# A change to a kernel

A Trainium2 kernel in Tile. Each change is traced through the code before it is run; then its result is given, and at the end why.

## The inputs

From the reference program:

~~~python
D_MODEL = 1024
BATCH = 1
SEQ = 512
DEPTH = 2
DEC_BATCH = 8
DEC_SEQ = 1
PAST_LEN = 1024
PAGE_SIZE = 128
RET_HEADS = 4
RET_DK = 64
RET_DV = 128
RET_CHUNK = 128
ATT_HEADS = 4
KV_HEADS = 2
HEAD_DIM = 64
WINDOW = 128
ATT_BLOCK = 128
CONV_CH = 256
CONV_K = 31
FFN_DIM = 2816
EPS = 1e-6
NEG_INF = -1e30
SPLITS = (RET_HEADS * RET_DK, RET_HEADS * RET_DK, RET_HEADS * RET_DV, RET_HEADS * RET_DV,
          ATT_HEADS * HEAD_DIM, KV_HEADS * HEAD_DIM, KV_HEADS * HEAD_DIM, 2 * CONV_CH)
IN_DIM = sum(SPLITS)
MIX_DIM = RET_HEADS * RET_DV + ATT_HEADS * HEAD_DIM + CONV_CH
kernel_name = 'hymba_style_retention_swa_conformer_step'
_drawn_inputs = setup_inputs
def setup_inputs(seed: int = 0) -> dict:
    key = jax.random.key(seed)
    ks = iter(jax.random.split(key, 32))
    f32 = jnp.float32
    def nrm(shape, scale):
        return jax.random.normal(next(ks), shape, f32) * scale
    def gain(shape):
        return 1.0 + nrm(shape, 0.1)
    swa_buf = min(WINDOW, PAST_LEN)
    return {
        'x_prompt': nrm((BATCH, SEQ, D_MODEL), 1.0),
        'x_sample': nrm((DEC_BATCH, DEC_SEQ, D_MODEL), 1.0),
        'state_ret': nrm((DEPTH, DEC_BATCH, RET_HEADS, RET_DK, RET_DV), 0.5),
        'cache_k_win': nrm((DEPTH, DEC_BATCH, swa_buf, KV_HEADS, HEAD_DIM), 1.0),
        'cache_v_win': nrm((DEPTH, DEC_BATCH, swa_buf, KV_HEADS, HEAD_DIM), 1.0),
        'state_conv': nrm((DEPTH, DEC_BATCH, CONV_K - 1, CONV_CH), 0.5),
        'ffn1_norm': gain((DEPTH, D_MODEL)),
        'ffn1_wg': nrm((DEPTH, D_MODEL, FFN_DIM), D_MODEL ** -0.5),
        'ffn1_wu': nrm((DEPTH, D_MODEL, FFN_DIM), D_MODEL ** -0.5),
        'ffn1_wd': nrm((DEPTH, FFN_DIM, D_MODEL), FFN_DIM ** -0.5),
        'mix_norm': gain((DEPTH, D_MODEL)),
        'w_in': nrm((DEPTH, D_MODEL, IN_DIM), D_MODEL ** -0.5),
        'ret_norm_g': gain((DEPTH, RET_HEADS, RET_DV)),
        'q_norm_g': gain((DEPTH, HEAD_DIM)),
        'k_norm_g': gain((DEPTH, HEAD_DIM)),
        'sinks': nrm((DEPTH, ATT_HEADS), 0.5),
        'conv_w': nrm((DEPTH, CONV_K, CONV_CH), CONV_K ** -0.5),
        'conv_b': nrm((DEPTH, CONV_CH), 0.02),
        'conv_ln_g': gain((DEPTH, CONV_CH)),
        'conv_ln_b': nrm((DEPTH, CONV_CH), 0.02),
        'conv_pw': nrm((DEPTH, CONV_CH, CONV_CH), CONV_CH ** -0.5),
        'w_out': nrm((DEPTH, MIX_DIM, D_MODEL), MIX_DIM ** -0.5),
        'ffn2_norm': gain((DEPTH, D_MODEL)),
        'ffn2_wg': nrm((DEPTH, D_MODEL, FFN_DIM), D_MODEL ** -0.5),
        'ffn2_wu': nrm((DEPTH, D_MODEL, FFN_DIM), D_MODEL ** -0.5),
        'ffn2_wd': nrm((DEPTH, FFN_DIM, D_MODEL), FFN_DIM ** -0.5),
    }
def setup_inputs(seed=0):
    import zlib
    import numpy as np
    out = dict(_drawn_inputs(seed))
    spreads = {}
    factors = {'q_norm_g': 3.873, 'sinks': 8.0, 'conv_b': 3.648, 'conv_ln_b': 7.222}
    for name, (base, spread) in spreads.items():
        noise = np.random.default_rng([zlib.crc32(name.encode()), seed]).standard_normal(out[name].shape)
        drawn = base * np.exp(spread * noise) if base else spread * noise
        out[name] = __import__('jax').numpy.asarray(drawn.astype(out[name].dtype))
    for name, factor in factors.items():
        out[name] = (out[name] * factor).astype(out[name].dtype)
    return out
~~~

## The kernel

This version passes the check below. Parts that the changes do not touch are left out, as marked.

~~~python
import math
from contextlib import ExitStack
import numpy as np
import concourse.bass as bass
import concourse.tile as tile
from concourse import mybir
from concourse._compat import with_exitstack
F32 = mybir.dt.float32
F32R = mybir.dt.float32r
AF = mybir.ActivationFunctionType
ALU = mybir.AluOpType
AX = mybir.AxisListType
DEPTH, D, SEQ, NB = 2, 1024, 512, 8
KD = D // 128
NT = SEQ + NB
HN = NT // 2
FFN = 2816
NF = FFN // 128
NG = 2
GF = NF // NG
CK = 31
EPS = 1e-6
UNIT = 2 * NT
CT = 8
LNEXP, SILU = "natural_log_exp_and_others", "silu_and_others"
P_OFF, P_COLS = {}, 0
# ... lines 27 to 32 left out
C_OFF, C_COLS = {}, 0
# ... lines 34 to 39 left out
def shape_constants():
    c = np.zeros((128, C_COLS), np.float64)
    def put(name, a):
        a = np.asarray(a, np.float64)
        a = a.reshape(a.shape[0], -1)
        c[: a.shape[0], C_OFF[name] : C_OFF[name] + a.shape[1]] = a
# ... lines 46 to 48 left out
    p = np.arange(128)
    put("ident", np.eye(128))
    j, i = p[:, None, None], p[None, None, :]
    put("decT", np.where(i >= j, 0.125 * np.exp(-lg[None, :, None] * (j + 1)), 0.0))
    head = 2 * np.arange(2)[None, :] + (p // 64)[:, None]
    put("qdec", np.exp(lg[head][:, :, None] * (i + 1)))
    put("kdec", 0.125 * np.exp(lg[None, :] * (127 - p[:, None])))
    put("cd", np.exp(lg[head] * 128))
    put("gs", np.exp(lg[head]))
    dist = p[:, None, None] + 128 - np.arange(256)[None, None, :]
    put("bias", np.where((dist >= 0) & (dist < 128), -slope[None, :, None] * dist, -1e30))
    r = np.arange(32)
    put("bias32", -slope[r // 8][:, None] * (127 - p[None, :]))
    put("diag32", (r % 8)[:, None] == np.arange(8)[None, :])
    put("pmask", np.broadcast_to(np.arange(8)[None, :, None] == (r % 8)[None, None, :], (128, 8, 32)))
    put("blk64", ((p // 64)[:, None] == (p // 64)[None, :]) / 64.0)
    return c.astype(np.float32)
INPROJ = (
    "CA0", "CG0", "CA1", "CG1", "AQ0", "AQ1", "AK0", "AV0", "RV0", "RV1", "RV2", "RV3",
    "RK0", "RK1", "RQ0", "RQ1", "RG0", "RG1", "RG2", "RG3",
)
OUT_A, OUT_B = ("A0", "A1"), ("R0", "R1", "R2", "R3", "C0", "C1")
@with_exitstack
def step_kernel(ctx: ExitStack, tc: tile.TileContext, io: dict):
    nc = tc.nc
    def pool(name, bufs, **kw):
        return ctx.enter_context(tc.tile_pool(name=name, bufs=bufs, **kw))
    const = pool("const", 1)
    wraw = pool("wraw", 3)
    wspl = pool("wspl", 3)
    units = pool("units", 20)
    work = pool("work", 6)
    small = pool("small", 1)
    psum = pool("psum", 4, space=bass.MemoryType.PSUM)
    dram = pool("dram", 2, space=bass.MemoryType.DRAM)
    x = const.tile([128, KD, NT], F32, name="x")
    xh = const.tile([128, KD, NT], F32R, name="xh")
    xl = const.tile([128, KD, NT], F32R, name="xl")
    acc = const.tile([128, NT], F32, name="acc")
    R = const.tile([128, NT], F32, name="R")
    Rd = const.tile([128, 2, NT], F32, name="Rd")
    par = const.tile([128, DEPTH, P_COLS], F32, name="par")
    cc = const.tile([128, C_COLS], F32, name="cc")
    epst = const.tile([128, 1], F32, name="epst")
    ones = {}
    def cst(name, *shape):
        n = int(np.prod(shape))
        a = cc[:, C_OFF[name] : C_OFF[name] + n]
        if len(shape) == 2:
            a = a.rearrange("p (a b) -> p a b", a=shape[0])
        return a
    def prm(l, name, i=0, n=1):
        o = P_OFF[name] + i
        return par[:, l, o : o + n]
    ident = cst("ident", 128)
    def v2(t):
        return t.rearrange("p (a b) -> p a b", a=2)
    def unit(dt=F32):
        return units.tile([128, UNIT], dt, tag="m", name="m")
    def wt(name, n=NT, dt=F32, bufs=None):
        return work.tile([128, n], dt, tag="t", name=name)
    def ptile():
        return psum.tile([128, 2, 512], F32, tag="o", name="o")
    NCH = io["w"].shape[0]
    raw, spl, at, pending = {}, {}, [0], []
    def ensure_load(i):
        if i < NCH and i not in raw:
            t = wraw.tile([128, CT * 128], F32, tag="w", name="w")
            nc.sync.dma_start(t, io["w"][i])
            raw[i] = t
    def split_hi(i):
        if i < NCH and i not in spl:
            ensure_load(i)
            t, raw[i] = raw[i], None
            h = wspl.tile([128, CT * 128], F32R, tag="wh", name="wh")
            lo = wspl.tile([128, CT * 128], F32R, tag="wl", name="wl")
            nc.scalar.copy(h, t)
            spl[i] = (h, lo)
            pending.append((h, lo, t))
    def split_lo():
        while pending:
            h, lo, t = pending.pop(0)
            nc.vector.tensor_sub(lo, t, h.bitcast(F32))
    def next_tile(ahead=True):
        i, c = divmod(at[0], CT)
        if c == 0 and ahead:
            for j in (i, i + 1, i + 2):
                split_hi(j)
            split_lo()
            ensure_load(i + 3)
            ensure_load(i + 4)
        at[0] += 1
        s = slice(c * 128, (c + 1) * 128)
        return spl[i][0][:, s], spl[i][1][:, s]
    def mm3(o, w, vh, vl, first, last):
        for i, (a, b) in enumerate(((w[0], vl), (w[0], vh), (w[1], vh))):
            for s in range(2):
                nc.tensor.matmul(
                    o[:, s, :HN], lhsT=a, rhs=b[:, s * HN : (s + 1) * HN],
                    start=first and i == 0, stop=last and i == 2,
                )
    act = [None]
    def table(name):
        if act[0] != name:
            nc.scalar.preload_act_table_set(name)
            act[0] = name
    def split(h, lo, src):
        nc.scalar.copy(h, src)
        nc.vector.tensor_sub(lo, src, h.bitcast(F32))
    def colsum(o, w, parts):
        for i, v in enumerate(parts):
            for s in range(2):
                nc.tensor.matmul(
                    o[:, s, :HN], lhsT=w, rhs=v[:, s * HN : (s + 1) * HN],
                    start=i == 0, stop=i == len(parts) - 1,
                )
    def rsqrt(out, o, fill=None, n=0):
        m = o[:, :, :HN]
        y0, t = wt("y0"), wt("nt")
        table(LNEXP)
        nc.scalar.activation(v2(y0), m, AF.Ln, bias=epst)
        nc.scalar.activation(y0, y0, AF.Exp, scale=-0.5)
        nc.scalar.activation(t, y0, AF.Square, scale=math.sqrt(0.5))
        if fill:
            fill(n)
        nc.vector.scalar_tensor_tensor(v2(t), m, epst[:, :1], v2(t), op0=ALU.add, op1=ALU.mult)
        nc.vector.scalar_tensor_tensor(out, t, 1.5, y0, op0=ALU.subtract, op1=ALU.mult, reverse0=True)
    def prep(l, gain, k):
        g = prm(l, gain, k)
        nc.scalar.activation(xh[:, k], x[:, k], AF.Copy, scale=g)
        nc.vector.scalar_tensor_tensor(
            xl[:, k], x[:, k], g, xh[:, k].bitcast(F32), op0=ALU.mult, op1=ALU.subtract
        )
        if k == 0:
            nc.scalar.activation(acc, x[:, k], AF.Square)
        else:
            s = wt("sq")
            nc.scalar.activation(s, x[:, k], AF.Square)
            nc.vector.tensor_add(acc, acc, s)
    def norm():
        ah, al = wt("ah", dt=F32R), wt("al", dt=F32R)
        split(ah, al, acc)
        o = ptile()
        colsum(o, ones[1024], (ah, al))
        rsqrt(R, o)
# ... lines 194 to 222 left out
    def mix(l, after):
        cq = []
        def fill(n):
            split_lo()
            for _ in range(min(n, len(cq))):
                cq.pop(0)()
        def two(t):
            return t[:, :UNIT].rearrange("p (c t) -> p c t", c=2)
        conv = {}
        def conv_setup(c):
            u = unit()
            ub = u[:, : 30 + SEQ]
            us = u[:, 30 + SEQ : 30 + SEQ + NB * CK].rearrange("p (b t) -> p b t", b=NB)
            nc.gpsimd.memset(ub[:, :30], 0.0)
            nc.gpsimd.dma_start(us[:, :, :30], io["s_conv"][l, c])
            conv["u", c] = ub, us
        def conv_a(c, o):
            if c == 0:
                conv["y"] = two(unit())
            conv_setup(c)
            a = wt("ca")
            nc.vector.scalar_tensor_tensor(v2(a), o[:, :, :HN], 0.5, v2(R), op0=ALU.mult, op1=ALU.mult)
            conv["a", c] = a
        def conv_g(c, o):
            g = wt("cg")
            ub, us = conv["u", c]
            a = conv.pop(("a", c))
            nc.vector.tensor_mul(v2(g), o[:, :, :HN], v2(R))
            table(SILU)
            nc.scalar.activation(g, g, AF.Tanh, scale=0.5)
            nc.vector.scalar_tensor_tensor(ub[:, 30:], g[:, :SEQ], 1.0, a[:, :SEQ], op0=ALU.add, op1=ALU.mult)
            nc.vector.scalar_tensor_tensor(us[:, :, 30], g[:, SEQ:], 1.0, a[:, SEQ:], op0=ALU.add, op1=ALU.mult)
            nc.gpsimd.dma_start(io["o_convp"][l, c], ub[:, SEQ:])
            nc.gpsimd.dma_start(io["o_convs"][l, c], us[:, :, 1:])
        def conv_tap(c, j):
            w = prm(l, "conv_w", c * CK + j)
            ub, y = conv["u", c][0], conv["y"][:, c, :SEQ]
            if j == 0:
                nc.vector.tensor_scalar(y, ub[:, :SEQ], w, prm(l, "conv_b", c), op0=ALU.mult, op1=ALU.add)
            else:
                nc.vector.scalar_tensor_tensor(y, ub[:, j : j + SEQ], w, y, op0=ALU.mult, op1=ALU.add)
        def conv_sample(c):
            t = wt("cs")[:, : NB * CK].rearrange("p (b t) -> p b t", b=NB)
            w = prm(l, "conv_w", c * CK, CK).unsqueeze(1).to_broadcast([128, NB, CK])
            y = conv["y"][:, c, SEQ:]
            nc.vector.tensor_mul(t, conv["u", c][1], w)
            nc.vector.reduce_sum(y, t, axis=AX.X)
            nc.vector.tensor_scalar(y, y, prm(l, "conv_b", c), None, op0=ALU.add)
        def conv_mean():
            y = conv["y"]
            conv["hl"] = hi, lo = two(unit(F32R)), two(unit(F32R))
            split(hi, lo, y)
            o = ptile()
            colsum(o, ones[256], [hi[:, 0], hi[:, 1], lo[:, 0], lo[:, 1]])
            yc = conv["yc"] = two(unit())
            for c in range(2):
                nc.vector.tensor_sub(v2(yc[:, c]), v2(y[:, c]), o[:, :, :HN])
            nc.scalar.activation(y, yc, AF.Square)
            split(hi, lo, y)
        def conv_norm():
            y, yc = conv["y"], conv["yc"]
            hi, lo = conv["hl"]
# ... lines 285 to 288 left out
            for c in range(2):
                nc.vector.tensor_mul(y[:, c], yc[:, c], r)
                table(SILU)
                nc.scalar.activation(
                    y[:, c], y[:, c], AF.Silu, scale=prm(l, "ln_g", c), bias=prm(l, "ln_b", c)
                )
                split(hi[:, c], lo[:, c], y[:, c])
        def conv_out():
            hi, lo = conv["hl"]
            conv["o"] = two(unit(F32R)), two(unit(F32R))
            for m in range(2):
                o = ptile()
                for k in range(2):
                    s = slice(k * 256 + m * 128, k * 256 + m * 128 + 128)
                    mm3(o, (pw[0][:, s], pw[1][:, s]), hi[:, k], lo[:, k], k == 0, k == 1)
                h_, l_ = (t[:, m] for t in conv["o"])
                nc.scalar.copy(v2(h_), o[:, :, :HN])
                nc.vector.tensor_sub(v2(l_), o[:, :, :HN], v2(h_).bitcast(F32))
        att = {}
        def att_setup():
            att["q"] = two(unit())
            kz = att["k"] = two(unit())
            for v in range(2):
                nc.gpsimd.memset(kz[64 * (1 - v) : 64 * (2 - v), v], 0.0)
            knew = att["knew"] = unit()[:, :1024].rearrange("p (b j) -> p b j", b=NB)
            vnew = att["vnew"] = unit()[:, :1024].rearrange("p (b j) -> p b j", b=NB)
            nc.gpsimd.dma_start(knew[:, :, :127], io["c_k"][l][:, :, 1:])
            nc.gpsimd.dma_start(vnew[:127], io["c_v"][l][:, 1:].rearrange("b j c -> j b c"))
            att["v"] = unit()[:, :NT]
            m = att["m"] = unit()
            att["vtk"] = m[:, :512].rearrange("p (c d) -> p c d", c=4)
            nc.gpsimd.memset(m[:, 512:768], 0.0)
            att["o"] = two(unit(F32R)), two(unit(F32R))
        def att_norm(name, o):
            a = wt("az")
            nc.vector.tensor_mul(v2(a), o[:, :, :HN], v2(R))
            s, h_, l_ = wt("asq"), wt("ah", dt=F32R), wt("al", dt=F32R)
            nc.scalar.activation(s, a, AF.Square)
            split(h_, l_, s)
            def rest():
                o = ptile()
                colsum(o, ones[64], (h_, l_))
                r = wt("ar")
                rsqrt(r, o, fill)
                if name == "AK0":
                    for v in range(2):
                        s = slice(64 * v, 64 * v + 64)
                        kz = att["k"][s, v]
                        nc.vector.scalar_tensor_tensor(
                            kz, a[s], prm(l, "k_g")[s], r[s], op0=ALU.mult, op1=ALU.mult
                        )
                        nc.scalar.copy(att["knew"][s, :, 127], kz[:, SEQ:])
                        nc.gpsimd.dma_start(io["o_kp"][l, s], kz[:, SEQ - 128 : SEQ])
                    nc.gpsimd.dma_start(io["o_ks"][l], att["knew"])
                else:
                    q = att["q"][:, int(name[2])]
                    nc.vector.scalar_tensor_tensor(q, a, qg8[:, l : l + 1], r, op0=ALU.mult, op1=ALU.mult)
            att[name] = rest
        def att_v(o):
            av = att["v"]
            nc.vector.tensor_mul(v2(av), o[:, :, :HN], v2(R))
            nc.gpsimd.dma_start(io["o_vp"][l], av[:, SEQ - 128 : SEQ])
            def rest():
                o = ptile()
                for c in range(4):
                    nc.tensor.transpose(o[:, 0, c * 128 : (c + 1) * 128], av[:, c * 128 : (c + 1) * 128], ident)
                nc.tensor.transpose(o[:NB, 1, :128], av[:, SEQ:], ident)
                nc.scalar.copy(att["vtk"].rearrange("p c d -> p (c d)"), o[:, 0])
                vs = small.tile([NB, 128], F32, tag="vs", name="vs")
                nc.scalar.copy(vs, o[:NB, 1, :128])
                nc.gpsimd.dma_start(att["vnew"][127:128], vs)
                nc.gpsimd.dma_start(io["o_vs"][l].rearrange("b j c -> j b c"), att["vnew"])
            att["AV0"] = rest
        def att_scores(n):
            nk = 128 if n == 0 else 256
            k0 = 0 if n == 0 else (n - 1) * 128
            P = unit()[:, : 4 * nk].rearrange("p (h s) -> p h s", h=4)
            att["P", n] = P
            st = small.tile([128, 16], F32, tag="st", name="st")
            mx, ng, den, es = (st[:, 4 * i : 4 * i + 4] for i in range(4))
            sk = prm(l, "sinks", 0, 4)
            o = ptile()
            sc = o.rearrange("p a (b s) -> p (a b) s", b=2)
            for h in range(4):
                v, g = h // 2, h % 2
                nc.tensor.matmul(
                    sc[:, h, :nk], lhsT=att["q"][:, g, n * 128 : (n + 1) * 128], rhs=att["k"][:, v, k0 : k0 + nk],
                    start=True, stop=True,
                )
            nc.vector.tensor_add(P, sc[:, :, :nk], cst("bias", 4, 256)[:, :, 256 - nk :])
            nc.vector.reduce_max(mx, P, axis=AX.X)
            nc.vector.tensor_max(mx, mx, sk)
# ... lines 381 to 391 left out
        def att_turn(n):
            nh = 1 if n == 0 else 2
            P, PT = att.pop(("P", n)), unit()
            att["PT", n] = PT
            o = ptile()
            for h in range(4):
                for s in range(nh):
                    i = h * nh + s
                    nc.tensor.transpose(
                        o[:, i // 4, (i % 4) * 128 : (i % 4 + 1) * 128], P[:, h, s * 128 : (s + 1) * 128], ident
                    )
            nc.scalar.copy(PT[:, : 512 * nh], o.rearrange("p a b -> p (a b)")[:, : 512 * nh])
        def att_values(n):
            nh = 1 if n == 0 else 2
            c0 = max(n - 1, 0)
            PT = att.pop(("PT", n))
            o = ptile()
            for g in range(2):
                for v in range(2):
                    for s in range(nh):
                        i = (2 * v + g) * nh + s
                        nc.tensor.matmul(
                            o[64 * v : 64 * v + 64, 0, g * 128 : (g + 1) * 128],
                            lhsT=att["vtk"][:, c0 + s, 64 * v : 64 * v + 64], rhs=PT[:, i * 128 : (i + 1) * 128],
                            start=s == 0, stop=s == nh - 1,
                        )
            h_, l_ = (t[:, :, n * 128 : (n + 1) * 128] for t in att["o"])
            src = o[:, 0, :256].rearrange("p (g t) -> p g t", g=2)
            nc.scalar.copy(h_, src)
            nc.vector.tensor_sub(l_, src, h_.bitcast(F32))
        def att_sample_q():
            qsm = att["m"][:, 512:768]
            for h in range(4):
                v, g = h // 2, h % 2
                s = slice(64 * v, 64 * v + 64)
                nc.scalar.copy(qsm[s, h * 8 : h * 8 + 232 : 33], att["q"][s, g, SEQ:])
        def att_sample_scores():
            st = small.tile([32, 8], F32, tag="st32", name="st32")
            mx, ng, den, es = (st[:, i : i + 1] for i in range(4))
            p32 = att["p32"] = small.tile([32, 128], F32, tag="p32", name="p32")
            qsm = att["m"][:, 512:768]
            o = ptile()
            for b in range(NB):
                nc.tensor.matmul(
                    o[:32, 0, :128], lhsT=qsm[:, b * 32 : (b + 1) * 32], rhs=att["knew"][:, b],
                    start=b == 0, stop=b == NB - 1,
                )
            nc.vector.tensor_add(p32, o[:32, 0, :128], cst("bias32", 128)[:32])
            nc.vector.reduce_max(mx, p32, axis=AX.X)
            sk = prm(l, "sink32")[:32]
# ... lines 442 to 448 left out
            nc.vector.tensor_scalar(p32, p32, den, None, op0=ALU.mult)
        def att_sample_turn():
            ptm = att["m"][:, 768:1024]
            o = ptile()
            nc.tensor.transpose(o[:, 0, :32], att["p32"], ident[:32, :32])
            nc.vector.tensor_mul(
                ptm.rearrange("p (b r) -> p b r", b=NB),
                o[:, 0, :32].unsqueeze(1).to_broadcast([128, NB, 32]), cst("pmask", 8, 32),
            )
        def att_sample_values():
            ptm = att["m"][:, 768:1024]
            o = ptile()
            for b in range(NB):
                nc.tensor.matmul(
                    o[:32, 0, :128], lhsT=ptm[:, b * 32 : (b + 1) * 32], rhs=att["vnew"][:, b],
                    start=b == 0, stop=b == NB - 1,
                )
            o32 = att["o32"] = small.tile([32, 128], F32, tag="o32", name="o32")
            nc.scalar.copy(o32, o[:32, 0, :128])
        def att_sample_out():
            o32 = att["o32"]
            o = ptile()
            nc.tensor.transpose(o[:, 0, :32], o32, ident[:32, :32])
            for v in range(2):
                s = slice(64 * v, 64 * v + 64)
                src = o[s, 0, 16 * v : 16 * v + 16].rearrange("p (g b) -> p g b", g=2)
                h_, l_ = (t[s, :, SEQ:] for t in att["o"])
                nc.scalar.copy(h_, src)
                nc.vector.tensor_sub(l_, src, h_.bitcast(F32))
        ret = {}
        def ret_setup():
            ret["kT"] = two(unit())
            ret["ktk"] = unit()[:, :1024].rearrange("p (c d) -> p c d", c=4)
            ret["vtk"] = [unit()[:, :1024].rearrange("p (c h v) -> p c h v", c=2, h=4) for _ in range(2)]
            su = small.tile([128, 112], F32, tag="su", name="su")
            ret["vs"] = su[:, :32].rearrange("p (h b) -> p h b", h=4)
            ret["qs"] = su[:, 32:96].rearrange("p (a r) -> p a r", a=2)
            ret["ks"] = su[:, 96:112].rearrange("p (a b) -> p a b", a=2)
            nc.gpsimd.memset(ret["qs"], 0.0)
        def ret_k(a, o):
            kT = ret["kT"][:, a]
            nc.vector.tensor_mul(v2(kT), o[:, :, :HN], v2(R))
            nc.scalar.copy(ret["ks"][:, a], kT[:, SEQ:])
            def rest():
                o = ptile()
                for c in range(4):
                    nc.tensor.transpose(o[:, 0, c * 128 : (c + 1) * 128], kT[:, c * 128 : (c + 1) * 128], ident)
                for e in range(2):
                    h = 2 * a + e
                    nc.vector.tensor_scalar(
                        ret["ktk"][:, :, 64 * h : 64 * h + 64],
                        o[:, 0].rearrange("p (c e d) -> p c e d", c=4, e=2)[:, :, e],
                        cst("kdec", 4)[:, h : h + 1], None, op0=ALU.mult,
                    )
            ret[f"RK{a}"] = rest
        def ret_v(h, o):
            vT = wt("vT")
            nc.vector.tensor_mul(v2(vT), o[:, :, :HN], v2(R))
            nc.scalar.copy(ret["vs"][:, h], vT[:, SEQ:])
            def rest():
                o = ptile()
                for c in range(4):
                    nc.tensor.transpose(o[:, 0, c * 128 : (c + 1) * 128], vT[:, c * 128 : (c + 1) * 128], ident)
                for i in range(2):
                    nc.scalar.copy(
                        ret["vtk"][i][:, :, h], o[:, 0, i * 256 : (i + 1) * 256].rearrange("p (c v) -> p c v", c=2)
                    )
            ret[f"RV{h}"] = rest
        def ret_vs():
            o = ptile()
            nc.tensor.transpose(o[:32, 0, :128], ret["vs"].rearrange("p h b -> p (h b)"), ident)
            vst = small.tile([32, 128], F32, tag="vst", name="vst")
            nc.scalar.copy(vst, o[:32, 0, :128])
            sc = ret["sc"] = dram.tile([32, 128], F32, tag="sc", name="sc")
            nc.gpsimd.dma_start(sc, vst)
        def ret_kv():
            S = ret["S"] = unit()[:, :1024].rearrange("p (c a v) -> p c a v", c=4, a=2)
            kv = [ptile() for _ in range(2)]
            for c in range(4):
                for h in range(4):
                    a, e = divmod(h, 2)
                    nc.tensor.matmul(
                        kv[c // 2][64 * e : 64 * e + 64, c % 2, a * 128 : (a + 1) * 128],
                        lhsT=ret["ktk"][:, c, 64 * h : 64 * h + 64], rhs=ret["vtk"][c // 2][:, c % 2, h],
                        start=True, stop=True,
                    )
            nc.scalar.copy(S[:, 0], kv[0][:, 0, :256].rearrange("p (a v) -> p a v", a=2))
            for c in range(1, 4):
                for a in range(2):
# ... lines 538 to 541 left out
            for e in range(2):
                nc.gpsimd.dma_start(
                    io["o_retp"][l].rearrange("(a e) d v -> e d a v", e=2)[e], S[64 * e : 64 * e + 64, 3]
                )
        def ret_load():
            ret["s0"], ret["vb"] = (
                [unit()[:, :1024].rearrange("p (b v) -> p b v", b=NB) for _ in range(2)] for _ in range(2)
            )
            for a in range(2):
                for e in range(2):
                    h, s = 2 * a + e, slice(64 * e, 64 * e + 64)
                    nc.gpsimd.dma_start(ret["s0"][a][s], io["s_ret"][l, :, h].rearrange("b d v -> d b v"))
                    nc.gpsimd.dma_start(
                        ret["vb"][a][s], ret["sc"][8 * h : 8 * h + 8].partition_broadcast(64)
                    )
        def ret_states(a):
            s0, vb = ret["s0"][a], ret["vb"][a]
            kb = ret["ks"][:, a].unsqueeze(2).to_broadcast([128, NB, 128])
            nc.vector.scalar_tensor_tensor(vb, vb, 0.125, kb, op0=ALU.mult, op1=ALU.mult)
            nc.vector.scalar_tensor_tensor(s0, s0, cst("gs", 2)[:, a : a + 1], vb, op0=ALU.mult, op1=ALU.add)
            for e in range(2):
                nc.gpsimd.dma_start(
                    io["o_rets"][l, :, 2 * a + e].rearrange("b d v -> d b v"), s0[64 * e : 64 * e + 64]
                )
        def ret_q(a, o):
            if a == 0:
                ret["q"] = [two(unit()) for _ in range(2)]
            q = ret["q"][a]
            for e in range(2):
                s = slice(64 * e, 64 * e + 64)
                nc.gpsimd.memset(q[64 * (1 - e) : 64 * (2 - e), e], 0.0)
                nc.vector.tensor_mul(v2(q[s, e]), o[s, :, :HN], v2(Rd[s, a]))
                h = 2 * a + e
                nc.scalar.copy(ret["qs"][s, a, h * 8 : h * 8 + 8], q[s, e, SEQ:])
        def ret_inner(c0):
            if c0 == 0:
                ret["oT"] = [two(unit()) for _ in range(2)]
            o = ptile()
            au = ret["a", c0] = unit()
            for i in range(2):
                t = slice((c0 + i) * 128, (c0 + i + 1) * 128)
                for h in range(4):
                    nc.tensor.matmul(
                        o[:, i, h * 128 : (h + 1) * 128], lhsT=ret["kT"][:, h // 2, t],
                        rhs=ret["q"][h // 2][:, h % 2, t], start=True, stop=True,
                    )
            nc.vector.tensor_mul(
                v2(au[:, :1024]), o, cst("decT", 512).unsqueeze(1).to_broadcast([128, 2, 512])
            )
        def ret_outer(c0):
            o = ptile()
            au = ret.pop(("a", c0))
            for i in range(2):
                c = c0 + i
                t = slice(c * 128, (c + 1) * 128)
                for h in range(4):
                    d = o[:, i, h * 128 : (h + 1) * 128]
                    nc.tensor.matmul(
                        d, lhsT=ret["vtk"][c // 2][:, c % 2, h],
                        rhs=au[:, (i * 4 + h) * 128 : (i * 4 + h + 1) * 128], start=True, stop=c == 0,
                    )
                    if c:
                        nc.tensor.matmul(
                            d, lhsT=ret["S"][:, c - 1, h // 2], rhs=ret["q"][h // 2][:, h % 2, t],
                            start=False, stop=True,
                        )
            for i in range(2):
                t = slice((c0 + i) * 128, (c0 + i + 1) * 128)
                for a in range(2):
                    nc.scalar.copy(
                        ret["oT"][a][:, :, t], o[:, i, a * 256 : (a + 1) * 256].rearrange("p (e t) -> p e t", e=2)
                    )
        def ret_sample():
# ... lines 615 to 621 left out
            so = ret["so"] = small.tile([32, 128], F32, tag="so", name="so")
# ... lines 623 to 627 left out
            nc.vector.reduce_sum(so, dm.rearrange("p b v -> p v b"), axis=AX.X)
        def ret_sample_out():
            o = ptile()
            nc.tensor.transpose(o[:, 0, :32], ret["so"], ident[:32, :32])
            for a in range(2):
                nc.scalar.copy(
                    ret["oT"][a][:, :, SEQ:], o[:, 0, 16 * a : 16 * a + 16].rearrange("p (e b) -> p e b", e=2)
                )
        def ret_square(h):
            s = wt("rsq")
            hl = ret["hl", h] = two(unit(F32R))
            nc.scalar.activation(s, ret["oT"][h // 2][:, h % 2], AF.Square)
            split(hl[:, 0], hl[:, 1], s)
        def ret_norm(h):
            oT = ret["oT"][h // 2][:, h % 2]
            hl = ret.pop(("hl", h))
            o = ptile()
            colsum(o, ones[128], (hl[:, 0], hl[:, 1]))
            r = wt("rr")
            rsqrt(r, o, fill)
            nc.vector.scalar_tensor_tensor(oT, oT, prm(l, "ret_g", h), r, op0=ALU.mult, op1=ALU.mult)
        def ret_gate(h, o):
            if h % 2 == 0:
                ret["g", h // 2] = two(unit())
            sg = ret["g", h // 2][:, h % 2]
            nc.vector.tensor_mul(v2(sg), o[:, :, :HN], v2(R))
        def ret_out(h):
            a, e = divmod(h, 2)
            if e == 0:
                ret["o", a] = two(unit(F32R)), two(unit(F32R))
            sg = ret["g", a][:, e]
            table(SILU)
            nc.scalar.activation(sg, sg, AF.Silu)
            nc.vector.tensor_mul(sg, sg, ret["oT"][a][:, e])
            h_, l_ = ret["o", a]
            split(h_[:, e], l_[:, e], sg)
        pwr = wt("pwr")[:, :512]
        nc.sync.dma_start(pwr, io["pw"][l])
        pw = (const.tile([128, 512], F32R, tag="pwh", name="pwh"), const.tile([128, 512], F32R, tag="pwl", name="pwl"))
        split(pw[0], pw[1], pwr)
        def late(d, n):
            d[n]()
        def do(f, *a):
            return lambda: f(*a)
        todo = {
            1: [do(fill, 1)],
            2: [do(fill, 4)],
            3: [do(fill, 4)],
            4: [do(fill, 5)],
            5: [do(late, att, "AQ0"), do(fill, 1)],
            6: [do(late, att, "AQ1"), do(fill, 1)],
            7: [do(late, att, "AK0"), att_sample_q, do(fill, 1)],
            8: [do(att_scores, 0), do(late, att, "AV0"), do(fill, 3)],
            9: [do(att_scores, 1), do(late, ret, "RV0"), do(att_turn, 0), do(fill, 2)],
            10: [do(att_scores, 2), do(att_values, 0), do(att_turn, 1), do(late, ret, "RV1"), do(fill, 3)],
            11: [do(att_scores, 3), do(att_values, 1), do(att_turn, 2), do(late, ret, "RV2"), do(fill, 4)],
            12: [do(late, ret, "RV3"), ret_vs, att_sample_scores, do(fill, 4), do(att_values, 2), do(att_turn, 3), ret_load, do(fill, 3)],
            13: [do(late, ret, "RK0"), do(att_values, 3), att_sample_turn, do(fill, 5)],
            14: [do(late, ret, "RK1"), att_sample_values, do(ret_states, 0), do(fill, 1)],
            15: [ret_kv, att_sample_out, do(ret_states, 1), do(fill, 2)],
            16: [do(ret_inner, 0), do(ret_inner, 2), do(fill, 6), ret_sample, do(fill, 2)],
            17: [do(ret_outer, 0), do(ret_outer, 2), do(fill, 6), ret_sample_out] + [do(ret_square, h) for h in range(4)],
            18: [do(fill, 99), conv_mean, do(ret_norm, 0), do(ret_norm, 1)],
            19: [do(ret_norm, 2), do(ret_norm, 3), conv_norm],
        }
        for i, name in enumerate(INPROJ):
            o = ptile()
            for k in range(KD):
                mm3(o, next_tile(False), xh[:, k], xl[:, k], k == 0, k == KD - 1)
            kind, n = name[:2], int(name[2])
            j = at[0] // CT
# ... lines 699 to 701 left out
            if i == 0:
                norm()
                for a in range(2):
                    nc.vector.tensor_mul(
                        Rd[:, a, :SEQ].rearrange("p (c t) -> p c t", c=4), R[:, :SEQ].rearrange("p (c t) -> p c t", c=4),
                        cst("qdec", 2, 128)[:, a].unsqueeze(1).to_broadcast([128, 4, 128]),
                    )
                    nc.vector.tensor_copy(Rd[:, a, SEQ:], R[:, SEQ:])
            if kind == "CA":
                conv_a(n, o)
            elif kind == "CG":
                conv_g(n, o)
                cq += [lambda c=n, j=j: conv_tap(c, j) for j in range(CK)]
                cq.append(lambda c=n: conv_sample(c))
            elif kind in ("AQ", "AK"):
                if name == "AQ0":
                    att_setup()
                att_norm(name, o)
# ... lines 720 to 730 left out
                ret_gate(n, o)
            for f in todo.get(i, []):
                f()
            fill(0)
        def part(name):
            j = int(name[1])
            h_, l_ = {"A": lambda: att["o"], "R": lambda: ret["o", j // 2], "C": lambda: conv["o"]}[name[0]]()
            return h_[:, j % 2], l_[:, j % 2]
        def w_out(names, m):
            o = ptile()
            for i, n in enumerate(names):
                mm3(o, next_tile(), *part(n), i == 0, i == len(names) - 1)
            nc.vector.tensor_add(v2(x[:, m]), v2(x[:, m]), o[:, :, :HN])
        steps = {0: [do(ret_out, 0)], 1: [do(ret_out, 1)], 2: [do(ret_out, 2)], 3: [do(ret_out, 3)], 5: [conv_out]}
        for m in range(KD):
            w_out(OUT_A, m)
            for f in steps.get(m, []):
                f()
        for m in range(KD):
            w_out(OUT_B, m)
            after(m)
    ctx.enter_context(tc.manual_schedule())
    nc.vector.memset(epst, EPS)
    nc.sync.dma_start(par, io["par"])
    for k in range(KD):
        nc.sync.dma_start(x[:, k], io["x"][k])
        if k == 1:
            ensure_load(0)
    nc.scalar.dma_start(cc, io["cc"])
    split_hi(0)
    split_lo()
    for k in range(KD):
        prep(0, "ffn1_norm", k)
    onef = const.tile([128, 128], F32, name="onef")
    for n in (1024, 256, 128):
        nc.vector.memset(onef, 1.0 / n)
        ones[n] = const.tile([128, 128], F32R, tag=f"one{n}", name=f"one{n}")
        nc.vector.tensor_copy(ones[n], onef)
    ones[64] = const.tile([128, 128], F32R, tag="one64", name="one64")
    nc.vector.tensor_copy(ones[64], cst("blk64", 128))
    qg8 = const.tile([128, DEPTH], F32, name="qg8")
# ... lines 772 to 780 left out
def host_arrays(i):
# ... lines 782 to 786 left out
    def cols(w):
        n, k, m = w.shape
        return w.reshape(n, k // 128, 128, m // 128, 128).transpose(0, 3, 2, 1, 4)
# ... lines 790 to 799 left out
    rq, rk, rv, rg, aq, ak, av, ca, cg = np.split(w, [256, 512, 1024, 1536, 1792, 1920, 2048, 2304], axis=2)
    aq = aq.reshape(DEPTH, D, 2, 2, 64).transpose(0, 1, 3, 2, 4).reshape(DEPTH, D, 256)
    by = dict(RQ=rq, RK=rk, RV=rv, RG=rg, AQ=aq, AK=ak, AV=av, CA=ca, CG=cg)
# ... lines 803 to 805 left out
    att = w[:, 512:768].reshape(DEPTH, 2, 2, 64, D).transpose(0, 2, 1, 3, 4).reshape(DEPTH, 256, D)
# ... lines 807 to 820 left out
    def feat(v):
        return v.reshape(DEPTH, -1, 128).transpose(2, 0, 1)
    def rows(v, n):
        return np.broadcast_to(v[None], (128, DEPTH, n))
    sink32 = np.tile(np.repeat(f["sinks"], 8, axis=1), (1, 4)).T[:, :, None]
    par = dict(
        ffn1_norm=feat(f["ffn1_norm"]), mix_norm=feat(f["mix_norm"]), ffn2_norm=feat(f["ffn2_norm"]),
        ret_g=f["ret_norm_g"].transpose(2, 0, 1),
        q_g=np.tile(f["q_norm_g"], (1, 2)).T[:, :, None], k_g=np.tile(f["k_norm_g"], (1, 2)).T[:, :, None],
# ... lines 830 to 840 left out
OUTS = dict(
# ... lines 842 to 845 left out
def kernel(**inputs):
# ... lines 847 to 849 left out
    arrays = host_arrays(inputs)
    io = {}
    for n, a in arrays.items():
        io[n] = nc.dram_tensor(f"in_{n}", a.shape, mybir.dt.from_np(a.dtype), kind="ExternalInput").ap()
    for n, s in OUTS.items():
        io[n] = nc.dram_tensor(f"out_{n}", s, F32, kind="ExternalOutput").ap()
    with tile.TileContext(nc) as tc:
        step_kernel(tc, io)
    r = _run(nc, [{f"in_{n}": a for n, a in arrays.items()}], core_ids=[0])
    o = {n: np.asarray(r.results[0][f"out_{n}"]) for n in OUTS}
    y = o["y"].reshape(D, NT).T
    c = np.ascontiguousarray
    return (
        c(y[:SEQ]).reshape(1, SEQ, D),
        c(y[SEQ:]).reshape(NB, 1, D),
        o["o_retp"].reshape(DEPTH, 1, 4, 64, 128),
        o["o_rets"],
        c(o["o_kp"].transpose(0, 2, 1)).reshape(DEPTH, 1, 128, 2, 64),
        c(o["o_ks"].transpose(0, 2, 3, 1)).reshape(DEPTH, NB, 128, 2, 64),
        c(o["o_vp"].transpose(0, 2, 1)).reshape(DEPTH, 1, 128, 2, 64),
        o["o_vs"].reshape(DEPTH, NB, 128, 2, 64),
        c(o["o_convp"].reshape(DEPTH, 256, 30).transpose(0, 2, 1)).reshape(DEPTH, 1, 30, 256),
        c(o["o_convs"].reshape(DEPTH, 256, NB, 30).transpose(0, 2, 3, 1)),
    )
~~~

## The check

Each version is built for the chip and then run in the instruction-level simulator with its race detector on. The run must end, and the outputs must be finite and agree with the reference within bounds. A version can fail by a data race, a semaphore race, a deadlock, NaN or inf, wrong values, a read of memory that it has not written, or a refusal by the build. The simulator fills memory that was never written with NaN and refuses most reads of bytes that still belong to an earlier tile. Tile gives a tile its slot at its first write; tiles of one tag take their slots in the order in which the code first writes them, while other ready work may be reordered; a deadlock over slots is found when the kernel is built.

## Change 1, to the kernel above

~~~diff
--- before.py
+++ after.py
@@ -64,10 +64,10 @@
     put("blk64", ((p // 64)[:, None] == (p // 64)[None, :]) / 64.0)
     return c.astype(np.float32)
 INPROJ = (
-    "CA0", "CG0", "CA1", "CG1", "AQ0", "AQ1", "AK0", "AV0", "RV0", "RV1", "RV2", "RV3",
-    "RK0", "RK1", "RQ0", "RQ1", "RG0", "RG1", "RG2", "RG3",
+    "CA0", "CG0", "CA1", "CG1", "RV0", "RV1", "RV2", "RV3", "RK0", "RK1", "RQ0", "RQ1",
+    "AQ0", "AQ1", "AK0", "AV0", "RG0", "RG1", "RG2", "RG3",
 )
-OUT_A, OUT_B = ("A0", "A1"), ("R0", "R1", "R2", "R3", "C0", "C1")
+OUT_A, OUT_B = ("R0", "R1", "R2", "R3"), ("A0", "A1", "C0", "C1")
 @with_exitstack
 def step_kernel(ctx: ExitStack, tc: tile.TileContext, io: dict):
     nc = tc.nc
@@ -346,14 +346,18 @@
             att[name] = rest
         def att_v(o):
             av = att["v"]
-            nc.vector.tensor_mul(v2(av), o[:, :, :HN], v2(R))
-            nc.gpsimd.dma_start(io["o_vp"][l], av[:, SEQ - 128 : SEQ])
+            nc.scalar.copy(v2(av), o[:, :, :HN])
+            nc.vector.tensor_mul(av[:, SEQ:], av[:, SEQ:], R[:, SEQ:])
             def rest():
                 o = ptile()
                 for c in range(4):
                     nc.tensor.transpose(o[:, 0, c * 128 : (c + 1) * 128], av[:, c * 128 : (c + 1) * 128], ident)
                 nc.tensor.transpose(o[:NB, 1, :128], av[:, SEQ:], ident)
-                nc.scalar.copy(att["vtk"].rearrange("p c d -> p (c d)"), o[:, 0])
+                for c in range(4):
+                    nc.scalar.activation(
+                        att["vtk"][:, c], o[:, 0, c * 128 : (c + 1) * 128], AF.Copy, scale=rt[:, c : c + 1]
+                    )
+                nc.gpsimd.dma_start(io["o_vp"][l], att["vtk"][:, 3])
                 vs = small.tile([NB, 128], F32, tag="vs", name="vs")
                 nc.scalar.copy(vs, o[:NB, 1, :128])
                 nc.gpsimd.dma_start(att["vnew"][127:128], vs)
@@ -476,6 +480,18 @@
                 nc.scalar.copy(h_, src)
                 nc.vector.tensor_sub(l_, src, h_.bitcast(F32))
         ret = {}
+        rk = small.tile([128, 20], F32, tag="rt", name="rt")
+        rt, kdr = rk[:, :4], rk[:, 4:].rearrange("p (c h) -> p c h", c=4)
+        def token_scales():
+            o = ptile()
+            for c in range(4):
+                nc.tensor.transpose(
+                    o[:, 0, 32 * c : 32 * c + 32], R[:32, c * 128 : (c + 1) * 128], ident[:32, :32]
+                )
+            nc.vector.tensor_copy(rt, o[:, 0, :128].rearrange("p (c r) -> p c r", c=4)[:, :, 0])
+            nc.vector.tensor_mul(
+                kdr, rt.unsqueeze(2).to_broadcast([128, 4, 4]), cst("kdec", 4).unsqueeze(1).to_broadcast([128, 4, 4])
+            )
         def ret_setup():
             ret["kT"] = two(unit())
             ret["ktk"] = unit()[:, :1024].rearrange("p (c d) -> p c d", c=4)
@@ -487,31 +503,29 @@
             nc.gpsimd.memset(ret["qs"], 0.0)
         def ret_k(a, o):
             kT = ret["kT"][:, a]
-            nc.vector.tensor_mul(v2(kT), o[:, :, :HN], v2(R))
-            nc.scalar.copy(ret["ks"][:, a], kT[:, SEQ:])
+            nc.scalar.copy(v2(kT), o[:, :, :HN])
+            nc.vector.tensor_mul(ret["ks"][:, a], kT[:, SEQ:], R[:, SEQ:])
             def rest():
                 o = ptile()
                 for c in range(4):
                     nc.tensor.transpose(o[:, 0, c * 128 : (c + 1) * 128], kT[:, c * 128 : (c + 1) * 128], ident)
-                for e in range(2):
-                    h = 2 * a + e
-                    nc.vector.tensor_scalar(
-                        ret["ktk"][:, :, 64 * h : 64 * h + 64],
-                        o[:, 0].rearrange("p (c e d) -> p c e d", c=4, e=2)[:, :, e],
-                        cst("kdec", 4)[:, h : h + 1], None, op0=ALU.mult,
-                    )
+                nc.vector.tensor_mul(
+                    ret["ktk"][:, :, 128 * a : 128 * a + 128].rearrange("p c (e d) -> p c e d", e=2),
+                    o[:, 0].rearrange("p (c e d) -> p c e d", c=4, e=2),
+                    kdr[:, :, 2 * a : 2 * a + 2].unsqueeze(3).to_broadcast([128, 4, 2, 64]),
+                )
             ret[f"RK{a}"] = rest
         def ret_v(h, o):
             vT = wt("vT")
-            nc.vector.tensor_mul(v2(vT), o[:, :, :HN], v2(R))
-            nc.scalar.copy(ret["vs"][:, h], vT[:, SEQ:])
+            nc.scalar.copy(v2(vT), o[:, :, :HN])
+            nc.vector.tensor_mul(ret["vs"][:, h], vT[:, SEQ:], R[:, SEQ:])
             def rest():
                 o = ptile()
                 for c in range(4):
                     nc.tensor.transpose(o[:, 0, c * 128 : (c + 1) * 128], vT[:, c * 128 : (c + 1) * 128], ident)
-                for i in range(2):
-                    nc.scalar.copy(
-                        ret["vtk"][i][:, :, h], o[:, 0, i * 256 : (i + 1) * 256].rearrange("p (c v) -> p c v", c=2)
+                for c in range(4):
+                    nc.scalar.activation(
+                        ret["vtk"][c // 2][:, c % 2, h], o[:, 0, c * 128 : (c + 1) * 128], AF.Copy, scale=rt[:, c : c + 1]
                     )
             ret[f"RV{h}"] = rest
         def ret_vs():
@@ -585,9 +599,11 @@
                         o[:, i, h * 128 : (h + 1) * 128], lhsT=ret["kT"][:, h // 2, t],
                         rhs=ret["q"][h // 2][:, h % 2, t], start=True, stop=True,
                     )
-            nc.vector.tensor_mul(
-                v2(au[:, :1024]), o, cst("decT", 512).unsqueeze(1).to_broadcast([128, 2, 512])
-            )
+            for i in range(2):
+                nc.vector.scalar_tensor_tensor(
+                    au[:, i * 512 : (i + 1) * 512], o[:, i], rt[:, c0 + i : c0 + i + 1], cst("decT", 512),
+                    op0=ALU.mult, op1=ALU.mult,
+                )
         def ret_outer(c0):
             o = ptile()
             au = ret.pop(("a", c0))
@@ -670,25 +686,25 @@
         def do(f, *a):
             return lambda: f(*a)
         todo = {
-            1: [do(fill, 1)],
+            1: [token_scales, do(fill, 1)],
             2: [do(fill, 4)],
-            3: [do(fill, 4)],
+            3: [do(fill, 3)],
             4: [do(fill, 5)],
-            5: [do(late, att, "AQ0"), do(fill, 1)],
-            6: [do(late, att, "AQ1"), do(fill, 1)],
-            7: [do(late, att, "AK0"), att_sample_q, do(fill, 1)],
-            8: [do(att_scores, 0), do(late, att, "AV0"), do(fill, 3)],
-            9: [do(att_scores, 1), do(late, ret, "RV0"), do(att_turn, 0), do(fill, 2)],
-            10: [do(att_scores, 2), do(att_values, 0), do(att_turn, 1), do(late, ret, "RV1"), do(fill, 3)],
-            11: [do(att_scores, 3), do(att_values, 1), do(att_turn, 2), do(late, ret, "RV2"), do(fill, 4)],
-            12: [do(late, ret, "RV3"), ret_vs, att_sample_scores, do(fill, 4), do(att_values, 2), do(att_turn, 3), ret_load, do(fill, 3)],
-            13: [do(late, ret, "RK0"), do(att_values, 3), att_sample_turn, do(fill, 5)],
-            14: [do(late, ret, "RK1"), att_sample_values, do(ret_states, 0), do(fill, 1)],
-            15: [ret_kv, att_sample_out, do(ret_states, 1), do(fill, 2)],
-            16: [do(ret_inner, 0), do(ret_inner, 2), do(fill, 6), ret_sample, do(fill, 2)],
-            17: [do(ret_outer, 0), do(ret_outer, 2), do(fill, 6), ret_sample_out] + [do(ret_square, h) for h in range(4)],
-            18: [do(fill, 99), conv_mean, do(ret_norm, 0), do(ret_norm, 1)],
-            19: [do(ret_norm, 2), do(ret_norm, 3), conv_norm],
+            5: [do(late, ret, "RV0"), do(fill, 5)],
+            6: [do(late, ret, "RV1"), do(fill, 6)],
+            7: [do(late, ret, "RV2"), do(fill, 6)],
+            8: [do(late, ret, "RV3"), ret_vs, do(fill, 5), ret_load],
+            9: [do(late, ret, "RK0"), do(fill, 4)],
+            10: [do(late, ret, "RK1"), do(fill, 1), do(ret_states, 0)],
+            11: [ret_kv, do(fill, 2), do(ret_states, 1)],
+            12: [do(ret_inner, 0), do(ret_inner, 2), do(fill, 3), ret_sample, do(fill, 2)],
+            13: [do(late, att, "AQ0"), do(ret_outer, 0), do(ret_outer, 2), do(fill, 2), ret_sample_out] + [do(ret_square, h) for h in range(4)],
+            14: [do(late, att, "AQ1"), do(ret_norm, 0)],
+            15: [do(late, att, "AK0"), att_sample_q, do(ret_norm, 1)],
+            16: [do(att_scores, 0), do(late, att, "AV0"), do(ret_norm, 2), do(fill, 2)],
+            17: [do(att_scores, 1), do(att_turn, 0), do(ret_norm, 3), do(fill, 1)],
+            18: [do(att_scores, 2), do(att_values, 0), do(att_turn, 1), do(fill, 99)],
+            19: [do(att_scores, 3), do(att_values, 1), do(att_turn, 2), att_sample_scores, conv_mean] + [do(ret_out, h) for h in range(4)],
         }
         for i, name in enumerate(INPROJ):
             o = ptile()
@@ -741,7 +757,12 @@
             for i, n in enumerate(names):
                 mm3(o, next_tile(), *part(n), i == 0, i == len(names) - 1)
             nc.vector.tensor_add(v2(x[:, m]), v2(x[:, m]), o[:, :, :HN])
-        steps = {0: [do(ret_out, 0)], 1: [do(ret_out, 1)], 2: [do(ret_out, 2)], 3: [do(ret_out, 3)], 5: [conv_out]}
+        steps = {
+            0: [do(att_values, 2), do(att_turn, 3), att_sample_turn],
+            1: [do(att_values, 3), att_sample_values, conv_norm],
+            2: [att_sample_out],
+            5: [conv_out],
+        }
         for m in range(KD):
             w_out(OUT_A, m)
             for f in steps.get(m, []):
@@ -866,7 +887,7 @@
         o["o_rets"],
         c(o["o_kp"].transpose(0, 2, 1)).reshape(DEPTH, 1, 128, 2, 64),
         c(o["o_ks"].transpose(0, 2, 3, 1)).reshape(DEPTH, NB, 128, 2, 64),
-        c(o["o_vp"].transpose(0, 2, 1)).reshape(DEPTH, 1, 128, 2, 64),
+        o["o_vp"].reshape(DEPTH, 1, 128, 2, 64),
         o["o_vs"].reshape(DEPTH, NB, 128, 2, 64),
         c(o["o_convp"].reshape(DEPTH, 256, 30).transpose(0, 2, 1)).reshape(DEPTH, 1, 30, 256),
         c(o["o_convs"].reshape(DEPTH, 256, NB, 30).transpose(0, 2, 3, 1)),
~~~

### Trace

1. Hunks, in order.
 - `INPROJ` is reordered: retention projections at 4 to 11, attention at 12 to 15, gates stay at 16 to 19. `OUT_A` becomes R0..R3 and `OUT_B` becomes A0, A1, C0, C1.
 - `att_v`: raw copy to `av`, sample columns times `R`, transposed blocks scaled by `rt`, `o_vp` stored from `vtk[:, 3]`.
 - New small tile `rt` [128, 20], and `token_scales` with one ptile.
 - `ret_k`, `ret_v`: raw copies, with scaling moved to `kdr` and `rt`.
 - `ret_inner`: two `scalar_tensor_tensor` with `rt`.
 - `todo` and `steps` are rewritten; the host no longer transposes `o_vp`.

2. Packing. The device takes weight tiles in `INPROJ`, then `OUT_A`, `OUT_B` order. Both loops consume 8*4 = 32 tiles, where before they took 16 and 48; the total stays 64. Whether the host follows the same constants lies in the omitted part of `host_arrays`, so it is not judged.

3. `token_scales` runs at todo 1; `norm()` wrote `R` at i = 0. `R` comes from a product with all-equal `ones[1024]`, so every partition holds the same row. Each transpose takes `R[:32, c*128:(c+1)*128]` to [128, 32] at columns 32c, the last ending at 128. Column r = 0 of each block gives `rt[p, c]` = R at token 128c+p. `kdr[p, c, h]` = rt*kdec occupies columns 4 to 20. The first reader is RV0's rest at todo 5. Written before read.

4. Is the retention algebra unchanged?
 - `ktk`: token-major k times `kdr`, which equals the former k*R*kdec. The 4x2x64 input pattern has three free dimensions, within the 4-D operand layout that the Trainium skill states on its SBUF page.
 - `vtk`: `scale=rt[:, c:c+1]` is per partition, hence per token.
 - `ret_inner`: PSUM partitions are key tokens j, so `rt[:, c0+i]` supplies the missing R. `cst("decT", 512)` is [128, 512], matching `o[:, i]`. There is one PSUM tensor input; the second is SBUF.
 - `ks`, `vs`: columns `SEQ:` times R, 8 wide.
 The values agree up to rounding.

5. `att_v`: `av[:, SEQ:]` is scaled in place before its transpose, so `vs` is as before. `vtk[:, 3]` is [tokens 384..511, channels], so `o_vp[l]` now has token rows, and the host reshape to (128, 2, 64) matches without the transpose.

6. Order of producers under the new `todo`:
 - `ret_vs` at 8: RV3 was projected at 7. `ret_load` follows `ret_vs`.
 - `ret_states` at 10 and 11: RK1 was projected at 9.
 - `ret_kv` at 11: the rests of RK0 and RK1 ran at 9 and 10. RQ1 is at 11, so `ret_inner` at 12 has q.
 - `ret_outer` and `ret_sample_out` precede `ret_square` in todo 13; the norms run at 14 to 17; `ret_out` at 19 follows RG3.
 - `att_scores(0)` at 16 follows all three norm rests; `AV0` rest at 16 precedes `att_values(0)` at 18.
 - `att["o"]` is complete at step 2 and `conv["o"]` at step 5, both before `OUT_B`.
 Every name exists before use.

7. Conv fills: 1+4+3+5+5+6+6 = 30 by i = 7, and 5 more at 8 finish channel 0's 32 entries before `ret_load`. `do(fill, 99)` at 18 empties the queue before `conv_mean` at 19.

8. Are 20 units enough, counted at first write? At i = 12 the live ones are y, u1, kT, vtk x2, s0 x2, ret q x2, S = 10. `att_setup` writes only kz, knew, vnew, m, giving 14; two `au` make 16. `ret_sample` is partly left out and may add some. At 13: kT and s0 gone, att q and two oT come, the `au`, vtk, S and q leave, then four hl, giving about 13. At 19, while `ret_out` runs: y, vnew, m, oT x2, g x2, P3, PT2, att o x2, hi, lo, yc = 14, plus two = 16, the second pair keeping it below 20. No stall needs a later release.

9. Work has 6 slots. Can it lock? Around AQ1 (i = 13), az0, ah0, al0, az1, asq1, ah1 fill six and al1 needs a seventh. AQ0's rest is first in todo 13; its `colsum` on TensorE reads only ah0, al0, freeing them. The passing order has the same count and the same release.

10. Next, AQ0's `r`: az0, az1, ah1, al1, y0, t are live, so `r` waits for AQ1's `colsum` at todo 14. What sits before that on TensorE now? Both `ret_outer`, `ret_sample_out`, and AK0's matmuls. The `ret_outer` inputs were written in todo 12 or earlier, and their PSUM evacuations are ScalarE copies ahead of `ret_square`'s first blocked `rsq`. AK0's chunk 14 must be in `spl` before i = 14 traces, so its `split_hi` is issued by the omitted lines 699 to 701 at i = 13 or earlier, before the blocked work. Its `lo` is flushed no later than by `fill(n)` inside `rsqrt`, which stands before the write of `r`. TensorE therefore reaches the colsum.

11. The same for AQ1's `r`: it needs AK0's colsum at todo 15, now behind `ret_norm(0)`'s colsum and AV0's matmuls. PSUM held meanwhile: ret_norm(0)'s o (its Ln waits on y0), AV0's o (its ScalarE copy is queued behind that Ln), and AK0's colsum o. That is three of four; AQ1's colsum o is released by the first `scalar_tensor_tensor`, ahead of `r`. hl0 was written before. Chunk 15 follows the argument of step 10. The chain moves, with one slot to spare.

12. The RV phase holds at most two `vT` besides conv scratch. `ret_sample` at 12 runs with az0, ah0, al0 held, leaving three work slots; its omitted lines are not guessed at.

13. SBUF. Printed tiles: x, xh, xl 49920; acc, R, Rd 8320; units 83200; work 12480; weights 36864; cc about 9792; five 128-wide tiles 2560; pw 4096; small about 3100; par about 824. The sum is near 211160 of about 212,800 bytes. The growth is 96 bytes for `rt`. Omitted tiles prevent an exact total, so a tight refusal stays possible but needs a margin below that growth.

14. Tables: `ret_norm` asks for LNEXP and `ret_out` for SILU through `table()`, in trace order; the new `AF.Copy` uses sit in every set according to the Trainium skill's ScalarE page. `conv_norm` at step 1 is followed by no exponential in the mix.

15. Weighing. The riskiest new access is `ret_norm(0)` placed between the AQ1 and AK0 rests while work slots are exhausted; the three-of-four PSUM count and `fill(n)` before `r` close it. The `rt` readers all follow todo 1. What remains open is only omitted packing, `ret_sample` and the SBUF margin. The expected outcome is a pass.

Verdict before the run: it passes the check (chance of passing: 77 in 100).

### Result

The version deadlocked.

~~~text
DeadlockException: Deadlock detected!
Tile w_5368 (needed by I-5369, InstDMACopy from kernel.py::117) is waiting for a slot of tag 'w' (without tag= or offset=, a tile's tag is its name) of pool 'wraw' (bufs=3); all of that tag's slots are held by w_5019, w_5135, w_5277.
Tile ar_5150 (needed by I-5159, InstTensorScalarPtr from kernel.py::175) is waiting for a slot of tag 't' of pool 'work' (bufs=6); all of that tag's slots are held by ah_5140, al_5141, az_5034, az_5137, nt_5152, y0_5151.
Tile o_5287 (needed by I-5288, InstMatmult from kernel.py::161) is waiting for a slot of tag 'o' (without tag= or offset=, a tile's tag is its name) of pool 'psum' (bufs=4); all of that tag's slots are held by o_5161, o_5178, o_5201, o_5225.
If the tiles on a line above must be live at the same time, raise bufs= for their tag or give some of them another tag.
  line 877, in kernel: with tile.TileContext(nc) as tc:
~~~

## Trying a fix

`ar_5150` is AQ0's `r` in todo 13. Work holds az0, az1, AQ1's ah and al, `y0` and `nt`, so `r` waits for AQ1's `colsum`, whose `o_5287` finds PSUM held by both `ret_outer` tiles (`o_5161`, `o_5178`), `ret_sample_out`'s `o_5201` and AK0's `o_5225`. Step 10 called the `ret_outer` evacuations free. They first write the `oT` units, and in tag "m" those follow `att["q"]`, first written by VectorE just behind the blocked I-5159. The units pool need not be full. VectorE also holds `o_5225`; the raw weights `w_5019`, `w_5135`, `w_5277` likely wait behind the same engines. The fault is `do(late, att, "AQ0")` ahead of `ret_outer`. A repair must let `oT` be written before that blocked write, without another work slot; reordering does this.

~~~diff
--- before.py
+++ after.py
@@ -699,5 +699,5 @@
             11: [ret_kv, do(fill, 2), do(ret_states, 1)],
             12: [do(ret_inner, 0), do(ret_inner, 2), do(fill, 3), ret_sample, do(fill, 2)],
-            13: [do(late, att, "AQ0"), do(ret_outer, 0), do(ret_outer, 2), do(fill, 2), ret_sample_out] + [do(ret_square, h) for h in range(4)],
+            13: [do(ret_outer, 0), do(ret_outer, 2), do(late, att, "AQ0"), do(fill, 2), ret_sample_out] + [do(ret_square, h) for h in range(4)],
             14: [do(late, att, "AQ1"), do(ret_norm, 0)],
             15: [do(late, att, "AK0"), att_sample_q, do(ret_norm, 1)],
~~~

`oT` now takes its units before `att["q"]`, so ScalarE empties three PSUM tiles and only AK0's stays held while AQ1's `colsum` runs. AQ1's `al` waits for AQ0's `colsum` behind `ret_outer`, but all `ret_outer` inputs come from todo 12 or earlier. No tile is added. At AQ1's `r`, `ret_norm(0)`, AV0 and AK0 need three PSUM tiles, and no new unit blocks them. Later stages and left-out lines remain the risk. Chance of passing: 77 in 100.

The patched version passed the check.

The run confirms that, with AQ0's rest behind both `ret_outer` calls, the version builds and its outputs agree; the patched version was not run on a chip. It does not test the account of `w_5368`, which rests in part on left-out lines. The patch cures the fault and gives up only AQ0's place ahead of `ret_outer`. "A repair must let `oT` be written before that blocked write" is too strong: running AQ1's rest right after AQ0's, ahead of `ret_outer`, should also free `ar`; untested.

## Why change 1 failed

The rule that decides the case is the stated one that tiles of one tag are first written in code order: a tile can wait with a free slot in its pool if an earlier tile of its tag has no first write yet. The message does not name such an edge.

In the kernel before change 1, no `ret_outer` stood between the AQ0 and AQ1 rests to fill PSUM, and `oT` was first written long after `att["q"]`.

On a chip. The build stops while the instructions are being ordered, so no program exists and nothing reaches a chip.

The trace in hindsight. Step 10 went wrong. It let the `ret_outer` evacuations run because they are "ScalarE copies ahead of `ret_square`'s first blocked `rsq`". Issue order was checked, but not whether their destination could take its slot.

Step 8 even wrote "att q and two oT come", but counted slots without applying first-write order, so its "No stall needs a later release" does not rule out a stall over that order.

Step 10 also made no PSUM count, though the tiles placed between the two rests leave none for AQ1's `colsum`. Step 11 counted "three of four" for a later `r`, which the failing schedule never reaches; the patched version does reach it and passes. Step 9's "same release" holds for AQ1's `al`, which did get its slot, but it says nothing of `ar`. Step 15's closure therefore falls for the failing version: it looked at `ret_norm(0)`, one stage too late.

To carry over. When a reordering puts new PSUM work between a tile that waits for a slot and the instruction that frees one, follow every evacuation to its destination tile. Check that no earlier first write of that tile's tag is itself behind the wait, and count the PSUM tiles held meanwhile.
